# One transformer block: two attention branches, gated merge, convolutional feed-forward

A Trainium2 kernel in Tile, and a series of changes to it. Each change is traced through the code, then its result is given.

The kernel builds a list of matmul steps and runs them in order with `run_step`. Weight blocks are loaded into "raw", split into "hi" and "lo" halves by ScalarE and VectorE, and staged ahead of the step that uses them; each product is three matmuls accumulated in a PSUM bank. Per-head attention work sits in `queue` and is emitted a few items per weight block by `run_queued`, between the matmuls of later steps. Activations live in one pool of [128, 512] tiles with the tag "s", joined after attention by a 14-buffer tag "e". Data dependences and slot releases are ordered by the scheduler; loads issued through `dma` also keep their program order.

## The inputs

The reference program's inputs, by name, type and shape:

~~~text
x: float32 [1, 512, 2048]
norm_mix: float32 [1, 2048]
w_in: float32 [1, 2048, 8704]
a_q_norm: float32 [1, 128]
a_k_norm: float32 [1, 128]
a_sink: float32 [1, 8]
b_q_norm: float32 [1, 128]
b_k_norm: float32 [1, 128]
b_rpb: float32 [1, 8, 15, 31]
w_branch_a: float32 [1, 1024, 2048]
w_branch_b: float32 [1, 1024, 2048]
w_out: float32 [1, 2048, 2048]
norm_ffn: float32 [1, 2048]
w_up: float32 [1, 2048, 11264]
conv_w: float32 [1, 3, 11264]
conv_b: float32 [1, 11264]
w_down: float32 [1, 5632, 2048]
~~~

## The kernel

This version passes the check below.

~~~python
import math
from collections import deque
from contextlib import ExitStack
from functools import partial
import concourse.bass as bass
import concourse.tile as tile
from concourse import mybir
from concourse.masks import make_identity
from concourse._compat import with_exitstack
F32 = mybir.dt.float32
F32R = mybir.dt.float32r
AF = mybir.ActivationFunctionType
ALU = mybir.AluOpType
AX = mybir.AxisListType
PSUM = bass.MemoryType.PSUM
P = 128
D = 2048
S = 512
NT = S // P
KD = D // P
D_FF = 5632
HD = 128
EPS = 1e-6
ISQ = 1.0 / math.sqrt(HD)
SMALLS = (("gffn", 16), ("gqb", 1), ("gkb", 1), ("sink", 8), ("gqa", 128), ("gka", 128),
          ("cos", 256), ("sin", 256), ("mask_a", 384), ("mask_b", 112),
          ("conv_w", 264), ("conv_b", 88))
N_SLOTS, N_P, AHEAD = 60, 8, 400
C_QA, C_KVA, C_QB, C_KB, C_VB, C_GA, C_GB = 0, 1024, 1536, 2560, 3584, 4608, 6656
@with_exitstack
def trunk_kernel(
    ctx: ExitStack,
    tc: tile.TileContext,
    x, x_t, w_in, w_branch_a, w_branch_b, w_out, w_up, w_down,
    norm_mix, small_in, bias_b,
    out,
):
    nc = tc.nc
    pool = lambda name, bufs, **kw: ctx.enter_context(tc.tile_pool(name=name, bufs=bufs, **kw))
    const = pool("const", 1)
    wst = pool("wst", 3)
    big = pool("big", 1)
    tmp = pool("tmp", 1)
    small = pool("small", 4)
    att_ctx = ExitStack()
    attp = lambda name, bufs, **kw: att_ctx.enter_context(tc.tile_pool(name=name, bufs=bufs, **kw))
    att = attp("att", 1)
    banks = {
        "mm": attp("pmm", 4, space=PSUM),
        "at": attp("pat", 3, space=PSUM),
        "tr": attp("ptr", 1, space=PSUM),
    }
    def slot(dt=F32):
        return big.tile([P, S], dt, tag="s", name="s", bufs=N_SLOTS)
    def scratch():
        return tmp.tile([P, S], F32, tag="t", name="t", bufs=4)
    def bank(tag):
        return banks[tag].tile([P, S], F32, tag=tag, name=tag)
    def dma(dst, src):
        tc.keep_in_program_order(nc.sync.dma_start(dst, src))
    def mm(o, l, r, start, stop):
        nc.tensor.matmul(o, l, r, start=start, stop=stop, skip_group_check=True)
    gmix = const.tile([P, KD], F32, tag="gmix", name="gmix")
    dma(gmix, norm_mix)
    warm = const.tile([P, 1], F32, tag="warm", name="warm")
    nc.vector.memset(warm, 0.0)
    nc.scalar.activation(warm, warm, AF.Square)
    ident = const.tile([P, P], F32, tag="ident", name="ident")
    make_identity(nc, ident)
    mhalf = const.tile([P, 16], F32, tag="mhalf", name="mhalf")
    nc.gpsimd.memset(mhalf, -0.5)
    ones = const.tile([P, P], F32, tag="ones", name="ones")
    nc.gpsimd.memset(ones, 1.0)
    nsink = const.tile([P, 8], F32, tag="nsink", name="nsink")
    smalls = const.tile([P, small_in.shape[1]], F32, tag="smalls", name="smalls")
    part, at = {}, 0
    for name, width in SMALLS:
        part[name] = smalls[:, at:at + width]
        at += width
    gffn, gqb, gkb, mb = part["gffn"], part["gqb"], part["gkb"], part["mask_b"]
    gqa, gka, sink_s, ma, cb = part["gqa"], part["gka"], part["sink"], part["mask_a"], part["conv_b"]
    cw = part["conv_w"].rearrange("p (f w) -> p f w", w=3)
    cos_s = part["cos"].rearrange("p (t f) -> p t f", t=NT)
    sin_s = part["sin"].rearrange("p (t f) -> p t f", t=NT)
    def load_smalls():
        dma(smalls, small_in)
        nc.vector.tensor_scalar(nsink, sink_s, -1.0, None, op0=ALU.mult)
    steps, stream, queue = [], [], deque()
    def step(layout, w, cols, acts, evac, k0=0, nk=KD, before=None, pre=None, post=None, rate=2):
        width = sum(n for _, n in cols)
        kpb = 1024 // width
        steps.append((layout, kpb, width, nk, acts, evac, before, pre, post, rate))
        for k in range(0, nk, kpb):
            stream.append((w, k0 + k, kpb, cols))
    staged = deque()
    def stage():
        if not stream:
            return
        w, k, kpb, cols = stream.pop(0)
        raw = wst.tile([P, 1024], F32, tag="raw", name="raw", bufs=3)
        hi = wst.tile([P, 1024], F32R, tag="hi", name="hi", bufs=2)
        lo = wst.tile([P, 1024], F32R, tag="lo", name="lo", bufs=2)
        view, at = raw.rearrange("p (a n) -> p a n", a=kpb), 0
        for c, n in cols:
            dma(
                view[:, :, at:at + n],
                w[k * P:(k + kpb) * P, c:c + n].rearrange("(a p) n -> p a n", p=P))
            at += n
        nc.scalar.copy(hi, raw)
        nc.vector.tensor_tensor(lo, raw, hi.bitcast(F32), ALU.subtract)
        staged.append((hi.rearrange("p (a n) -> p a n", a=kpb),
                       lo.rearrange("p (a n) -> p a n", a=kpb)))
    def run_queued(n):
        with tc.high_priority(offset=AHEAD):
            for _ in range(min(n, len(queue))):
                queue.popleft()()
    def run_step(layout, kpb, width, nk, acts, evac, before, pre, post, rate):
        if pre:
            pre()
        outs = width // P if layout == "f" else NT
        ps = [bank("mm") for _ in range(outs)]
        for kb in range(nk // kpb):
            if before:
                before(kb)
            hi, lo = staged.popleft()
            stage()
            run_queued(rate)
            for o in range(outs):
                for a in range(kpb):
                    k = kb * kpb + a
                    ah, al = acts[k]
                    c = slice(o * P, (o + 1) * P)
                    if layout == "f":
                        lh, ll, rh, rl = hi[:, a, c], lo[:, a, c], ah, al
                    else:
                        lh, ll, rh, rl = ah[:, c], al[:, c], hi[:, a], lo[:, a]
                    dst = ps[o] if layout == "f" else ps[o][:, :width]
                    mm(dst, lh, rh, k == 0, False)
                    mm(dst, lh, rl, False, False)
                    mm(dst, ll, rh, False, k == nk - 1)
        for o in range(outs):
            evac(o, ps[o])
        if post:
            post()
    def split(src, alloc=slot, g=None):
        hi, lo = alloc(F32R), alloc(F32R)
        if g is None:
            nc.scalar.copy(hi, src)
            nc.vector.tensor_tensor(lo, src, hi.bitcast(F32), ALU.subtract)
        else:
            nc.scalar.activation(hi, src, AF.Copy, scale=g)
            nc.vector.scalar_tensor_tensor(
                lo, src, g, hi.bitcast(F32), op0=ALU.mult, op1=ALU.subtract)
        return hi, lo
    def rs_from(ss, n, count):
        nc.vector.tensor_scalar(ss, ss, 1.0 / count, EPS, op0=ALU.mult, op1=ALU.add)
        nc.gpsimd.tensor_tensor(ss, ss, mhalf[:, :n], ALU.pow)
    def square_sum(sums, t, n, src):
        nc.scalar.activation(scratch(), src, AF.Square, accum_out=sums[:, t, n:n + 1])
    def row_factor(name, sums):
        rs = const.tile([P, NT], F32, tag="rs" + name, name="rs")
        nc.vector.tensor_reduce(rs, sums, AX.X, ALU.add)
        rs_from(rs, NT, D)
        b = bank("tr" if "tr" in banks else "mm")
        for t in range(NT):
            dg = scratch()[:, :P]
            nc.vector.tensor_scalar(dg, ident, rs[:, t:t + 1], None, op0=ALU.mult)
            nc.tensor.matmul(b[:, t * P:(t + 1) * P], ones, dg, start=True, stop=True)
        row = const.tile([P, S], F32, tag="row", name="row")
        nc.scalar.copy(row, b)
        return rs, row
    hT, h2T, rows = [], [], {}
    sums_m = const.tile([P, NT, 4], F32, tag="sums", name="sums")
    sums_f = const.tile([P, NT, 4], F32, tag="sums2", name="sums")
    xt = []
    def load_xT(n):
        for k in range(len(xt), len(xt) + n):
            xt.append(slot())
            dma(xt[k], x_t[k * P:(k + 1) * P])
    def first_loads():
        load_xT(1)
        stage()
        load_xT(5)
    def split_hT(kb):
        for k in range(4 * kb, 4 * kb + 4):
            hT.append(split(xt[k], g=gmix[:, k:k + 1]))
        load_xT(min(4, KD - len(xt)))
    def load_rows(kb):
        for i in range(3 * kb, min(3 * kb + 3, 16)):
            n, t = i // NT, i % NT
            xs = slot()
            dma(xs, x[t * P:(t + 1) * P, n * 512:(n + 1) * 512])
            square_sum(sums_m, t, n, xs)
        if kb == 0:
            load_smalls()
        if kb == 6:
            rows["rs"], rows["m"] = row_factor("m", sums_m)
    def head_square(ps, nh, t, sums):
        raw = att.tile([P, 4, HD], F32, tag="qr", name="qr", bufs=5)
        nc.scalar.activation(raw[:, :nh], ps[:, :nh * HD].rearrange("p (h d) -> p h d", d=HD),
                             AF.Copy, scale=rows["rs"][:, t:t + 1])
        sq = scratch().rearrange("p (h d) -> p h d", d=HD)
        nc.scalar.activation(sq[:, :nh], raw[:, :nh], AF.Square)
        rs = sums[:, t, :nh]
        nc.vector.tensor_reduce(rs, sq[:, :nh], AX.X, ALU.add)
        rs_from(rs, nh, HD)
        return raw
    def head_norm(raw, nh, t, sums):
        nc.vector.tensor_tensor(
            raw[:, :nh], raw[:, :nh],
            sums[:, t, :nh].unsqueeze(2).to_broadcast([P, nh, HD]), ALU.mult)
    def rotary(raw, nh, g, t):
        nc.vector.tensor_tensor(
            raw[:, :nh], raw[:, :nh], g.unsqueeze(1).to_broadcast([P, nh, HD]), ALU.mult)
        r4 = raw.rearrange("p h (two f) -> p h two f", two=2)[:, :nh]
        a = scratch().rearrange("p (h two f) -> p h two f", two=2, f=HD // 2)[:, :nh]
        b = scratch().rearrange("p (h two f) -> p h two f", two=2, f=HD // 2)[:, :nh]
        cs = cos_s[:, t].unsqueeze(1).unsqueeze(1).to_broadcast([P, nh, 2, HD // 2])
        sn = sin_s[:, t].unsqueeze(1).unsqueeze(1).to_broadcast([P, nh, 2, HD // 2])
        nc.vector.tensor_tensor(a, r4, cs, ALU.mult)
        nc.vector.tensor_tensor(b, r4, sn, ALU.mult)
        nc.vector.tensor_tensor(r4[:, :, 0], a[:, :, 0], b[:, :, 1], ALU.subtract)
        nc.vector.tensor_tensor(r4[:, :, 1], a[:, :, 1], b[:, :, 0], ALU.add)
    def heads_T(tiles, h, g=None, grid=False):
        b = bank("tr")
        bv = b.rearrange("p (j r c) -> p r j c", j=4, r=8)
        for t in range(NT):
            o = bv[:, 2 * t:2 * t + 2] if grid else b[:, t * P:(t + 1) * P]
            nc.tensor.transpose(o, tiles[t][:, h], ident)
        return split(b, g=g)
    def row_heads(cols, nh, rotate, finish, on_evac=None, then=(), **kw):
        tiles, sums, res = [None] * NT, small.tile([P, NT, 4], F32, tag="rq", name="rq", bufs=3), [None] * nh
        def evac(t, ps):
            if on_evac:
                on_evac(t, ps)
            tiles[t] = head_square(ps, nh, t, sums)
        def rows_of(t):
            head_norm(tiles[t], nh, t, sums)
            if rotate is not None:
                rotary(tiles[t], nh, rotate, t)
        def head(h):
            res[h] = finish(tiles, h)
        def post():
            queue.extend(partial(rows_of, t) for t in range(NT))
            queue.extend(partial(head, h) for h in range(nh))
            queue.extend(then)
        step("t", w_in, cols, hT, evac, post=post, **kw)
        return res
    def v_b(pair, late, **kw):
        raws, res = [], [None] * 2
        def evac(m, ps):
            v = slot()
            nc.scalar.copy(
                v.rearrange("p (j r c) -> p j r c", j=4, r=8),
                ps.rearrange("p (r j c) -> p j r c", j=4, r=8))
            raws.append(v)
        def head(h):
            v = raws[h].rearrange("p (j r c) -> p j r c", j=4, r=8)
            nc.vector.tensor_tensor(
                v, v, rows["m"].rearrange("p (r j c) -> p j r c", j=4, r=8), ALU.mult)
            b = bank("tr")
            for j in range(4):
                nc.tensor.transpose(
                    b[:, j * P:(j + 1) * P], raws[h][:, j * P:(j + 1) * P], ident)
            res[h] = split(b)
        heads = [partial(head, h) for h in range(2)]
        step("f", w_in, [(C_VB + pair * 256, 256)], hT, evac,
             post=None if late else lambda: queue.extend(heads), **kw)
        return res, heads
    def kq_b(pair, v):
        def finish(tiles, h):
            return heads_T(tiles, h, gqb if h < 2 else gkb, grid=True)
        def run(i):
            h = pair * 2 + i
            attention_b(h, res[i], res[2 + i], v[i])
        res = row_heads(
            [(C_QB + pair * 256, 256), (C_KB + pair * 256, 256)], 4, None, finish,
            then=[partial(run, 0), partial(run, 1)])
    def kv_a(**kw):
        vh, vl = [], []
        def evac_v(t, ps):
            if t % 2 == 0:
                vh.append(slot(F32R))
                vl.append(slot(F32R))
            half = slice((t % 2) * 256, (t % 2) * 256 + 256)
            rs = rows["rs"][:, t:t + 1]
            nc.scalar.activation(vh[-1][:, half], ps[:, 256:], AF.Copy, scale=rs)
            nc.vector.scalar_tensor_tensor(
                vl[-1][:, half], ps[:, 256:], rs, vh[-1][:, half].bitcast(F32),
                op0=ALU.mult, op1=ALU.subtract)
        k = row_heads([(C_KVA, 512)], 2, gka, heads_T, on_evac=evac_v, **kw)
        return k, (vh, vl)
    def q_a(half, k, v):
        def run(i):
            h = half * 4 + i
            attention_a(h, res[i], k, v)
        res = row_heads([(C_QA + half * 512, 512)], 4, gqa, heads_T,
                        then=[partial(run, i) for i in range(4)])
    def attention(dst, q, k, v_at, add_bias, sink_h=None, grid=False):
        nm = small.tile([P, 4], F32, tag="nm", name="nm")
        sm = small.tile([P, 4], F32, tag="sm", name="sm")
        pr, spans = [], []
        for j in range(4):
            k0, k1 = max(0, j - 1), min(4, j + 2)
            n = (k1 - k0) * P
            b = bank("at")
            qh, ql = q[0][:, j * P:(j + 1) * P], q[1][:, j * P:(j + 1) * P]
            kh, kl = k[0][:, k0 * P:k1 * P], k[1][:, k0 * P:k1 * P]
            mm(b[:, :n], qh, kh, True, False)
            mm(b[:, :n], qh, kl, False, False)
            mm(b[:, :n], ql, kh, False, True)
            s = att.tile([P, 384], F32, tag="p", name="p", bufs=N_P)
            add_bias(j, k0, n, b[:, :n], s[:, :n])
            nc.vector.tensor_reduce(nm[:, j:j + 1], s[:, :n], AX.X, ALU.max, negate=True)
            pr.append(s)
            spans.append((k0, k1, n))
        if sink_h is not None:
            nc.vector.tensor_scalar(nm, nm, nsink[:, sink_h:sink_h + 1], None, op0=ALU.min)
        for j in range(4):
            n = spans[j][2]
            nc.scalar.activation(
                pr[j][:, :n], pr[j][:, :n], AF.Exp, bias=nm[:, j:j + 1], accum_out=sm[:, j:j + 1])
        if sink_h is not None:
            es = small.tile([P, 4], F32, tag="es", name="es")
            nc.scalar.activation(es, nm, AF.Exp, bias=sink_s[:, sink_h:sink_h + 1])
            nc.vector.tensor_tensor(sm, sm, es, ALU.add)
        rc = small.tile([P, 4], F32, tag="rc", name="rc")
        nc.vector.reciprocal(rc, sm)
        for j in range(4):
            n = spans[j][2]
            nc.scalar.activation(pr[j][:, :n], pr[j][:, :n], AF.Copy, scale=rc[:, j:j + 1])
        acc = bank("at")
        for kt in range(4):
            j0, j1 = max(0, kt - 1), min(4, kt + 2)
            n = (j1 - j0) * P
            b = bank("at")
            for j in range(j0, j1):
                off = (kt - spans[j][0]) * P
                nc.tensor.transpose(
                    b[:, (j - j0) * P:(j - j0 + 1) * P], pr[j][:, off:off + P], ident)
            ph = att.tile([P, 384], F32R, tag="ph", name="ph", bufs=2)
            pl = att.tile([P, 384], F32R, tag="pl", name="pl", bufs=2)
            nc.scalar.copy(ph[:, :n], b[:, :n])
            nc.vector.tensor_tensor(pl[:, :n], b[:, :n], ph[:, :n].bitcast(F32), ALU.subtract)
            vh, vl = v_at(kt)
            o = acc[:, j0 * P:j1 * P]
            mm(o, vh, ph[:, :n], kt == 0, False)
            mm(o, vh, pl[:, :n], False, False)
            mm(o, vl, ph[:, :n], False, kt == 3)
        res = att.tile([P, S], F32, tag="o", name="o", bufs=2)
        if grid:
            nc.scalar.copy(
                res.rearrange("p (r j c) -> p j r c", j=4, r=8),
                acc.rearrange("p (j r c) -> p j r c", j=4, r=8))
        else:
            nc.scalar.copy(res, acc)
        nc.scalar.dma_start(dst, res)
    def attention_b(h, q, k, v):
        bias = att.tile([P, 384], F32, tag="bias", name="bias", bufs=2)
        dma(bias, bias_b[:, h * 384:(h + 1) * 384])
        def add_bias(j, k0, n, ps, s):
            off = (k0 - j + 1) * P
            m0, nt = ((0, 2), (32, 3), (32, 3), (80, 2))[j]
            nc.vector.scalar_tensor_tensor(
                s, ps, ISQ, bias[:, off:off + n], op0=ALU.mult, op1=ALU.add)
            s4 = s.rearrange("p (i r c) -> p i r c", i=nt, c=16)
            msk = mb[:, m0:m0 + nt * 16].rearrange("p (i c) -> p i c", c=16)
            nc.vector.tensor_tensor(
                s4, s4, msk.unsqueeze(2).to_broadcast([P, nt, 8, 16]), ALU.add)
        attention(out_b[h], q, k,
                  lambda kt: (v[0][:, kt * P:(kt + 1) * P], v[1][:, kt * P:(kt + 1) * P]),
                  add_bias, grid=True)
    def attention_a(h, q, k, v):
        g = h // 4
        def add_bias(j, k0, n, ps, s):
            off = (k0 - j + 1) * P
            nc.vector.scalar_tensor_tensor(
                s, ps, ISQ, ma[:, off:off + n], op0=ALU.mult, op1=ALU.add)
        def v_at(kt):
            c = (kt % 2) * 256 + g * P
            return v[0][kt // 2][:, c:c + P], v[1][kt // 2][:, c:c + P]
        attention(out_a[h], q, k[g], v_at, add_bias, sink_h=h)
    dram = pool("dram", 1, space=bass.MemoryType.DRAM)
    out_a = [dram.tile([P, S], F32, name=f"out_a{h}") for h in range(8)]
    out_b = [dram.tile([P, S], F32, name=f"out_b{h}") for h in range(8)]
    v_next, late = v_b(0, True, before=split_hT, pre=first_loads)
    ka, va = kv_a(before=load_rows, then=late)
    q_a(0, ka, va)
    q_a(1, ka, va)
    for pair in range(4):
        kq_b(pair, v_next)
        if pair < 3:
            v_next, _ = v_b(pair + 1, False)
    post = {}
    def end_attention():
        run_queued(len(queue))
        att_ctx.close()
        post["pool"] = pool("post", 1)
        banks.clear()
        banks["mm"] = pool("pmm2", 8, space=PSUM)
    def extra(dt=F32):
        return post["pool"].tile([P, S], dt, tag="e", name="e", bufs=14)
    sga, sgb, merged, oa, ob = {}, {}, [None] * KD, [], []
    def gates(c0, store, base, alloc, **kw):
        def evac(m, ps):
            s = alloc()
            nc.vector.tensor_tensor(s, ps, rows["m"], ALU.mult)
            store[base + m] = s
        step("f", w_in, [(c0 + base * P, 512)], hT, evac, **kw)
    def branch(w, m0, acts, evac, **kw):
        step("f", w, [(m0 * P, 512)], acts, lambda m, ps: evac(m0 + m, ps), nk=8, **kw)
    def evac_a(m, ps):
        s = sga[m]
        nc.scalar.activation(s, s, AF.Sigmoid)
        nc.vector.tensor_tensor(s, ps, s, ALU.mult)
    def evac_b(m, ps):
        s, r = sgb[m], sga[m]
        nc.scalar.activation(s, s, AF.Sigmoid)
        nc.vector.tensor_tensor(s, ps, s, ALU.mult)
        nc.vector.tensor_tensor(r, r, s, ALU.add)
        merged[m] = split(r)
    for blk in range(2):
        gates(C_GA, sga, blk * 4, slot)
    for blk in range(2, 4):
        gates(C_GA, sga, blk * 4, extra, pre=end_attention if blk == 2 else None)
    def split_out(dst, src):
        for o in src:
            t = scratch()
            nc.sync.dma_start(t, o)
            dst.append(split(t))
    for blk in range(4):
        branch(w_branch_a, blk * 4, oa, evac_a, pre=partial(split_out, oa, out_a) if blk == 0 else None)
    for blk in range(4):
        gates(C_GB, sgb, blk * 4, extra if blk == 3 else slot)
    for blk in range(4):
        branch(w_branch_b, blk * 4, ob, evac_b, pre=partial(split_out, ob, out_b) if blk == 0 else None)
    x2 = [[None] * 4 for _ in range(NT)]
    def project_out(n):
        def pre():
            for t in range(NT):
                x2[t][n] = extra() if n < 3 else slot()
                dma(x2[t][n], x[t * P:(t + 1) * P, n * 512:(n + 1) * 512])
        def evac(t, ps):
            nc.vector.tensor_tensor(x2[t][n], ps, x2[t][n], ALU.add)
            square_sum(sums_f, t, n, x2[t][n])
        def post():
            for k in range(4 * n, 4 * n + 4):
                b = bank("mm")
                for t in range(NT):
                    nc.tensor.transpose(
                        b[:, t * P:(t + 1) * P], x2[t][n][:, (k % 4) * P:(k % 4 + 1) * P], ident)
                h2T.append(split(b, g=gffn[:, k:k + 1]))
        step("t", w_out, [(n * 512, 512)], merged, evac, pre=pre, post=post)
    for n in range(4):
        project_out(n)
    def conv(idx, ps):
        o, u = slot(), scratch()
        nc.vector.tensor_tensor(u, ps, rows["f"], ALU.mult)
        nc.scalar.activation(o, u, AF.Identity, bias=cb[:, idx:idx + 1], scale=cw[:, idx, 1:2])
        nc.vector.scalar_tensor_tensor(
            o[:, 1:], u[:, :S - 1], cw[:, idx, 0:1], o[:, 1:], op0=ALU.mult, op1=ALU.add)
        nc.vector.scalar_tensor_tensor(
            o[:, :S - 1], u[:, 1:], cw[:, idx, 2:3], o[:, :S - 1], op0=ALU.mult, op1=ALU.add)
        return o
    def up(c):
        tg, acts = [], []
        def evac_gate(m, ps):
            g = conv(c * 4 + m, ps)
            sg = scratch()
            nc.scalar.activation(sg, g, AF.Sigmoid)
            nc.vector.tensor_tensor(g, g, sg, ALU.mult)
            tg.append(g)
        def evac_val(m, ps):
            v = conv(44 + c * 4 + m, ps)
            nc.vector.tensor_tensor(v, tg[m], v, ALU.mult)
            acts.append(split(v))
        def before(kb):
            if c == 0 and kb == 5:
                rows["f"] = row_factor("f", sums_f)[1]
        step("f", w_up, [(c * 512, 512)], h2T, evac_gate, before=before)
        step("f", w_up, [(D_FF + c * 512, 512)], h2T, evac_val)
        return acts
    def down(c, acts, last):
        for n in range(4):
            def evac(t, ps, n=n):
                nc.vector.tensor_tensor(x2[t][n], ps, x2[t][n], ALU.add)
                if last:
                    nc.sync.dma_start(
                        out[t * P:(t + 1) * P, n * 512:(n + 1) * 512], x2[t][n])
            step("t", w_down, [(n * 512, 512)], acts, evac, k0=c * 4, nk=4)
    chunks = D_FF // 512
    prev = up(0)
    for c in range(1, chunks):
        cur = up(c)
        down(c - 1, prev, False)
        prev = cur
    down(chunks - 1, prev, True)
    for st in steps:
        run_step(*st)
def kernel(**inputs):
    import numpy as np
    import concourse.bacc as bacc
    from concourse.bass_utils import run_bass_kernel_spmd
    a = {k: np.asarray(v) for k, v in inputs.items()}
    f = np.float32
    cols = lambda v: np.ascontiguousarray(v.reshape(-1, P).T)
    rep = lambda v: np.ascontiguousarray(np.broadcast_to(v.reshape(1, -1), (P, v.size)))
    half = HD // 2
    inv = (10000.0 ** (-np.arange(half) * (2.0 / HD))).astype(f)
    ang = (np.arange(S, dtype=f)[:, None] * inv[None, :]).astype(np.float64)
    tab = lambda v: np.ascontiguousarray(
        v.astype(f).reshape(NT, P, half).transpose(1, 0, 2))
    qi, ki = np.arange(P)[:, None], np.arange(384)[None, :] - P
    mask_a = np.where(np.abs(qi - ki) <= 128, 0.0, -1e30).astype(f)
    def col_mask(j, t0, t1):
        qc = 16 * j + np.arange(P)[:, None] % 16
        kc = 16 * t0 + np.arange(16 * (t1 - t0))[None, :]
        cs = np.clip(qc - 8, 0, 48)
        return np.where((kc >= cs) & (kc < cs + 16), 0.0, -1e30)
    mask_b = np.concatenate(
        [col_mask(0, 0, 2), col_mask(1, 0, 3), col_mask(3, 2, 4)], axis=1).astype(f)
    rq, cq = np.arange(P) // 16, np.arange(P) % 16
    dr = np.arange(8)[None, None, :, None] - rq[:, None, None, None] + 7
    dc = np.clip(16 * (np.arange(3)[None, :, None, None] - 1)
                 + np.arange(16)[None, None, None, :] - cq[:, None, None, None] + 15, 0, 30)
    bias_b = a["b_rpb"][0][:, dr, dc].transpose(1, 0, 2, 3, 4).reshape(P, 8 * 384)
    smalls = {
        "gffn": cols(a["norm_ffn"][0]), "gqb": cols(a["b_q_norm"][0]),
        "gkb": cols(a["b_k_norm"][0]), "sink": rep(a["a_sink"][0]),
        "gqa": rep(a["a_q_norm"][0]), "gka": rep(a["a_k_norm"][0]),
        "cos": tab(np.cos(ang)), "sin": tab(np.sin(ang)),
        "mask_a": mask_a, "mask_b": mask_b,
        "conv_w": np.ascontiguousarray(a["conv_w"][0].reshape(3, -1, P).transpose(2, 1, 0)),
        "conv_b": cols(a["conv_b"][0]),
    }
    arrays = {
        "x": a["x"][0], "x_t": a["x"][0].T,
        "w_in": a["w_in"][0], "w_branch_a": a["w_branch_a"][0],
        "w_branch_b": a["w_branch_b"][0], "w_out": a["w_out"][0],
        "w_up": a["w_up"][0], "w_down": a["w_down"][0],
        "norm_mix": cols(a["norm_mix"][0]),
        "small": np.concatenate([
            smalls[name].reshape(P, width) for name, width in SMALLS], axis=1),
        "bias_b": bias_b,
    }
    arrays = {f"in_{k}": np.ascontiguousarray(v) for k, v in arrays.items()}
    nc = bacc.Bacc("TRN2", target_bir_lowering=False, num_devices=1)
    args = [nc.dram_tensor(n, v.shape, mybir.dt.from_np(v.dtype), kind="ExternalInput").ap()
            for n, v in arrays.items()]
    args.append(nc.dram_tensor("out_x", (S, D), F32, kind="ExternalOutput").ap())
    with tile.TileContext(nc, schedule_with_timeline_sim=True) as tc:
        trunk_kernel(tc, *args)
    r = run_bass_kernel_spmd(nc, [arrays], core_ids=[0])
    return r.results[0]["out_x"].reshape(1, S, D)
~~~

## The check

Each version is built for the chip and then run in the instruction-level simulator with its race detector on. The run must end, and the outputs must be finite and agree with the reference within bounds. A version can fail by a data race (a PSUM bank conflict among them), a semaphore race, a deadlock, NaN or inf, wrong values, a read of memory that it has not written, or a refusal by the build. The simulator fills memory that was never written with NaN and refuses most reads of bytes that still belong to an earlier tile. Tile gives a tile its slot at its first write; tiles of one tag take their slots in the order in which the code first writes them, while other ready work may be reordered; a deadlock over slots is found when the kernel is built.

## Change 1, to the kernel above

~~~diff
--- before.py
+++ after.py
@@ -25,7 +25,7 @@
 SMALLS = (("gffn", 16), ("gqb", 1), ("gkb", 1), ("sink", 8), ("gqa", 128), ("gka", 128),
           ("cos", 256), ("sin", 256), ("mask_a", 384), ("mask_b", 112),
           ("conv_w", 264), ("conv_b", 88))
-N_SLOTS, N_P, AHEAD = 60, 8, 400
+N_SLOTS, N_P = 62, 6
 C_QA, C_KVA, C_QB, C_KB, C_VB, C_GA, C_GB = 0, 1024, 1536, 2560, 3584, 4608, 6656
 @with_exitstack
 def trunk_kernel(
@@ -111,9 +111,8 @@
         staged.append((hi.rearrange("p (a n) -> p a n", a=kpb),
                        lo.rearrange("p (a n) -> p a n", a=kpb)))
     def run_queued(n):
-        with tc.high_priority(offset=AHEAD):
-            for _ in range(min(n, len(queue))):
-                queue.popleft()()
+        for _ in range(min(n, len(queue))):
+            queue.popleft()()
     def run_step(layout, kpb, width, nk, acts, evac, before, pre, post, rate):
         if pre:
             pre()
@@ -166,7 +165,7 @@
             dg = scratch()[:, :P]
             nc.vector.tensor_scalar(dg, ident, rs[:, t:t + 1], None, op0=ALU.mult)
             nc.tensor.matmul(b[:, t * P:(t + 1) * P], ones, dg, start=True, stop=True)
-        row = const.tile([P, S], F32, tag="row", name="row")
+        row = const.tile([P, S], F32, tag="row" + name, name="row")
         nc.scalar.copy(row, b)
         return rs, row
     hT, h2T, rows = [], [], {}
@@ -181,10 +180,11 @@
         load_xT(1)
         stage()
         load_xT(5)
+        stage()
+        load_xT(10)
     def split_hT(kb):
         for k in range(4 * kb, 4 * kb + 4):
             hT.append(split(xt[k], g=gmix[:, k:k + 1]))
-        load_xT(min(4, KD - len(xt)))
     def load_rows(kb):
         for i in range(3 * kb, min(3 * kb + 3, 16)):
             n, t = i // NT, i % NT
@@ -196,7 +196,7 @@
         if kb == 6:
             rows["rs"], rows["m"] = row_factor("m", sums_m)
     def head_square(ps, nh, t, sums):
-        raw = att.tile([P, 4, HD], F32, tag="qr", name="qr", bufs=5)
+        raw = att.tile([P, 4, HD], F32, tag="qr", name="qr", bufs=6)
         nc.scalar.activation(raw[:, :nh], ps[:, :nh * HD].rearrange("p (h d) -> p h d", d=HD),
                              AF.Copy, scale=rows["rs"][:, t:t + 1])
         sq = scratch().rearrange("p (h d) -> p h d", d=HD)
@@ -272,7 +272,7 @@
             return heads_T(tiles, h, gqb if h < 2 else gkb, grid=True)
         def run(i):
             h = pair * 2 + i
-            attention_b(h, res[i], res[2 + i], v[i])
+            out_b[h] = attention_b(h, res[i], res[2 + i], v[i])
         res = row_heads(
             [(C_QB + pair * 256, 256), (C_KB + pair * 256, 256)], 4, None, finish,
             then=[partial(run, 0), partial(run, 1)])
@@ -293,10 +293,10 @@
     def q_a(half, k, v):
         def run(i):
             h = half * 4 + i
-            attention_a(h, res[i], k, v)
+            out_a[h] = attention_a(h, res[i], k, v)
         res = row_heads([(C_QA + half * 512, 512)], 4, gqa, heads_T,
                         then=[partial(run, i) for i in range(4)])
-    def attention(dst, q, k, v_at, add_bias, sink_h=None, grid=False):
+    def attention(q, k, v_at, add_bias, sink_h=None, grid=False):
         nm = small.tile([P, 4], F32, tag="nm", name="nm")
         sm = small.tile([P, 4], F32, tag="sm", name="sm")
         pr, spans = [], []
@@ -347,14 +347,14 @@
             mm(o, vh, ph[:, :n], kt == 0, False)
             mm(o, vh, pl[:, :n], False, False)
             mm(o, vl, ph[:, :n], False, kt == 3)
-        res = att.tile([P, S], F32, tag="o", name="o", bufs=2)
+        res = slot()
         if grid:
             nc.scalar.copy(
                 res.rearrange("p (r j c) -> p j r c", j=4, r=8),
                 acc.rearrange("p (j r c) -> p j r c", j=4, r=8))
         else:
             nc.scalar.copy(res, acc)
-        nc.scalar.dma_start(dst, res)
+        return res
     def attention_b(h, q, k, v):
         bias = att.tile([P, 384], F32, tag="bias", name="bias", bufs=2)
         dma(bias, bias_b[:, h * 384:(h + 1) * 384])
@@ -367,9 +367,8 @@
             msk = mb[:, m0:m0 + nt * 16].rearrange("p (i c) -> p i c", c=16)
             nc.vector.tensor_tensor(
                 s4, s4, msk.unsqueeze(2).to_broadcast([P, nt, 8, 16]), ALU.add)
-        attention(out_b[h], q, k,
-                  lambda kt: (v[0][:, kt * P:(kt + 1) * P], v[1][:, kt * P:(kt + 1) * P]),
-                  add_bias, grid=True)
+        return attention(q, k, lambda kt: (v[0][:, kt * P:(kt + 1) * P], v[1][:, kt * P:(kt + 1) * P]),
+                         add_bias, grid=True)
     def attention_a(h, q, k, v):
         g = h // 4
         def add_bias(j, k0, n, ps, s):
@@ -379,10 +378,8 @@
         def v_at(kt):
             c = (kt % 2) * 256 + g * P
             return v[0][kt // 2][:, c:c + P], v[1][kt // 2][:, c:c + P]
-        attention(out_a[h], q, k[g], v_at, add_bias, sink_h=h)
-    dram = pool("dram", 1, space=bass.MemoryType.DRAM)
-    out_a = [dram.tile([P, S], F32, name=f"out_a{h}") for h in range(8)]
-    out_b = [dram.tile([P, S], F32, name=f"out_b{h}") for h in range(8)]
+        return attention(q, k[g], v_at, add_bias, sink_h=h)
+    out_a, out_b = [None] * 8, [None] * 8
     v_next, late = v_b(0, True, before=split_hT, pre=first_loads)
     ka, va = kv_a(before=load_rows, then=late)
     q_a(0, ka, va)
@@ -485,7 +482,7 @@
             def evac(t, ps, n=n):
                 nc.vector.tensor_tensor(x2[t][n], ps, x2[t][n], ALU.add)
                 if last:
-                    nc.sync.dma_start(
+                    nc.scalar.dma_start(
                         out[t * P:(t + 1) * P, n * 512:(n + 1) * 512], x2[t][n])
             step("t", w_down, [(n * 512, 512)], acts, evac, k0=c * 4, nk=4)
     chunks = D_FF // 512
~~~

The change keeps each attention result in a "s" slot instead of DRAM, drops the raised priority of queued work, loads and stages further ahead, and resizes several pools. Two things are to be checked: whether the 62 "s" slots hold hT, sga, out_b and the new oa tiles together during split_out, and whether two blocks staged in first_loads fit the two-buffer hi and lo tags.

At the first `branch` step tag "s" holds 32 hT tiles, 8 of sga, 8 of out_a and 8 of out_b: 56 of 62. `split_out` writes 16 oa tiles, and each out_a tile is free once copied to scratch. With out_b held throughout, the sum would be 32 + 8 + 8 + 16 = 64. But `nc.sync.dma_start(t, o)` is not kept in program order, and no step between the two `split_out` calls takes a "t" tile. The out_b copies are therefore next in that four-buffer tag: the copy of out_b[i] needs only oa[4 + i] split. Before oa[7], three out_b tiles have left: 32 + 8 + 5 + 14 = 59, and its pair makes 61.

`first_loads` stages blocks 0 and 1, filling both hi and both lo buffers. In `run_step`, `popleft` takes block kb and `stage()` emits block kb + 2, whose hi write waits for the matmuls of block kb. Those read block kb, their step's activations and their banks, and nothing of block kb + 2, so this wait closes no circle.

Verdict: it passes the check.

Result: the version passed the check.

## Change 2, to the kernel above

This one passes the check and is taken as given; a later change starts from it.

~~~diff
--- before.py
+++ after.py
@@ -25,7 +25,7 @@
 SMALLS = (("gffn", 16), ("gqb", 1), ("gkb", 1), ("sink", 8), ("gqa", 128), ("gka", 128),
           ("cos", 256), ("sin", 256), ("mask_a", 384), ("mask_b", 112),
           ("conv_w", 264), ("conv_b", 88))
-N_SLOTS, N_P, AHEAD = 60, 8, 400
+N_SLOTS, N_P = 60, 8
 C_QA, C_KVA, C_QB, C_KB, C_VB, C_GA, C_GB = 0, 1024, 1536, 2560, 3584, 4608, 6656
 @with_exitstack
 def trunk_kernel(
@@ -111,9 +111,8 @@
         staged.append((hi.rearrange("p (a n) -> p a n", a=kpb),
                        lo.rearrange("p (a n) -> p a n", a=kpb)))
     def run_queued(n):
-        with tc.high_priority(offset=AHEAD):
-            for _ in range(min(n, len(queue))):
-                queue.popleft()()
+        for _ in range(min(n, len(queue))):
+            queue.popleft()()
     def run_step(layout, kpb, width, nk, acts, evac, before, pre, post, rate):
         if pre:
             pre()
@@ -292,10 +291,15 @@
         return k, (vh, vl)
     def q_a(half, k, v):
         def run(i):
-            h = half * 4 + i
-            attention_a(h, res[i], k, v)
+            behind(attention_a(half * 4 + i, res[i], k, v))
         res = row_heads([(C_QA + half * 512, 512)], 4, gqa, heads_T,
                         then=[partial(run, i) for i in range(4)])
+    pending = []
+    def behind(finish=None):
+        if pending:
+            pending.pop()()
+        if finish:
+            pending.append(finish)
     def attention(dst, q, k, v_at, add_bias, sink_h=None, grid=False):
         nm = small.tile([P, 4], F32, tag="nm", name="nm")
         sm = small.tile([P, 4], F32, tag="sm", name="sm")
~~~

## Change 3, on top of change 2

~~~diff
--- before.py
+++ after.py
@@ -25,7 +25,8 @@
 SMALLS = (("gffn", 16), ("gqb", 1), ("gkb", 1), ("sink", 8), ("gqa", 128), ("gka", 128),
           ("cos", 256), ("sin", 256), ("mask_a", 384), ("mask_b", 112),
           ("conv_w", 264), ("conv_b", 88))
-N_SLOTS, N_P = 60, 8
+N_SLOTS, N_P, AHEAD = 60, 8, 400
+N_SC, N_TR, N_ACC = 1, 2, 1
 C_QA, C_KVA, C_QB, C_KB, C_VB, C_GA, C_GB = 0, 1024, 1536, 2560, 3584, 4608, 6656
 @with_exitstack
 def trunk_kernel(
@@ -47,8 +48,9 @@
     att = attp("att", 1)
     banks = {
         "mm": attp("pmm", 4, space=PSUM),
-        "at": attp("pat", 3, space=PSUM),
-        "tr": attp("ptr", 1, space=PSUM),
+        "sc": attp("psc", N_SC, space=PSUM),
+        "tr": attp("ptr", N_TR, space=PSUM),
+        "acc": attp("pacc", N_ACC, space=PSUM),
     }
     def slot(dt=F32):
         return big.tile([P, S], dt, tag="s", name="s", bufs=N_SLOTS)
@@ -111,8 +113,9 @@
         staged.append((hi.rearrange("p (a n) -> p a n", a=kpb),
                        lo.rearrange("p (a n) -> p a n", a=kpb)))
     def run_queued(n):
-        for _ in range(min(n, len(queue))):
-            queue.popleft()()
+        with tc.high_priority(offset=AHEAD):
+            for _ in range(min(n, len(queue))):
+                queue.popleft()()
     def run_step(layout, kpb, width, nk, acts, evac, before, pre, post, rate):
         if pre:
             pre()
@@ -270,8 +273,7 @@
         def finish(tiles, h):
             return heads_T(tiles, h, gqb if h < 2 else gkb, grid=True)
         def run(i):
-            h = pair * 2 + i
-            attention_b(h, res[i], res[2 + i], v[i])
+            behind(attention_b(pair * 2 + i, res[i], res[2 + i], v[i]))
         res = row_heads(
             [(C_QB + pair * 256, 256), (C_KB + pair * 256, 256)], 4, None, finish,
             then=[partial(run, 0), partial(run, 1)])
@@ -307,7 +309,7 @@
         for j in range(4):
             k0, k1 = max(0, j - 1), min(4, j + 2)
             n = (k1 - k0) * P
-            b = bank("at")
+            b = bank("sc")
             qh, ql = q[0][:, j * P:(j + 1) * P], q[1][:, j * P:(j + 1) * P]
             kh, kl = k[0][:, k0 * P:k1 * P], k[1][:, k0 * P:k1 * P]
             mm(b[:, :n], qh, kh, True, False)
@@ -333,11 +335,13 @@
         for j in range(4):
             n = spans[j][2]
             nc.scalar.activation(pr[j][:, :n], pr[j][:, :n], AF.Copy, scale=rc[:, j:j + 1])
-        acc = bank("at")
+        return partial(attention_out, dst, pr, spans, v_at, grid)
+    def attention_out(dst, pr, spans, v_at, grid):
+        acc = bank("acc")
         for kt in range(4):
             j0, j1 = max(0, kt - 1), min(4, kt + 2)
             n = (j1 - j0) * P
-            b = bank("at")
+            b = bank("tr")
             for j in range(j0, j1):
                 off = (kt - spans[j][0]) * P
                 nc.tensor.transpose(
@@ -371,9 +375,10 @@
             msk = mb[:, m0:m0 + nt * 16].rearrange("p (i c) -> p i c", c=16)
             nc.vector.tensor_tensor(
                 s4, s4, msk.unsqueeze(2).to_broadcast([P, nt, 8, 16]), ALU.add)
-        attention(out_b[h], q, k,
-                  lambda kt: (v[0][:, kt * P:(kt + 1) * P], v[1][:, kt * P:(kt + 1) * P]),
-                  add_bias, grid=True)
+        return attention(
+            out_b[h], q, k,
+            lambda kt: (v[0][:, kt * P:(kt + 1) * P], v[1][:, kt * P:(kt + 1) * P]),
+            add_bias, grid=True)
     def attention_a(h, q, k, v):
         g = h // 4
         def add_bias(j, k0, n, ps, s):
@@ -383,7 +388,7 @@
         def v_at(kt):
             c = (kt % 2) * 256 + g * P
             return v[0][kt // 2][:, c:c + P], v[1][kt // 2][:, c:c + P]
-        attention(out_a[h], q, k[g], v_at, add_bias, sink_h=h)
+        return attention(out_a[h], q, k[g], v_at, add_bias, sink_h=h)
     dram = pool("dram", 1, space=bass.MemoryType.DRAM)
     out_a = [dram.tile([P, S], F32, name=f"out_a{h}") for h in range(8)]
     out_b = [dram.tile([P, S], F32, name=f"out_b{h}") for h in range(8)]
@@ -398,6 +403,7 @@
     post = {}
     def end_attention():
         run_queued(len(queue))
+        behind()
         att_ctx.close()
         post["pool"] = pool("post", 1)
         banks.clear()
@@ -489,7 +495,7 @@
             def evac(t, ps, n=n):
                 nc.vector.tensor_tensor(x2[t][n], ps, x2[t][n], ALU.add)
                 if last:
-                    nc.sync.dma_start(
+                    dma(
                         out[t * P:(t + 1) * P, n * 512:(n + 1) * 512], x2[t][n])
             step("t", w_down, [(n * 512, 512)], acts, evac, k0=c * 4, nk=4)
     chunks = D_FF // 512
@@ -552,7 +558,7 @@
     args = [nc.dram_tensor(n, v.shape, mybir.dt.from_np(v.dtype), kind="ExternalInput").ap()
             for n, v in arrays.items()]
     args.append(nc.dram_tensor("out_x", (S, D), F32, kind="ExternalOutput").ap())
-    with tile.TileContext(nc, schedule_with_timeline_sim=True) as tc:
+    with tile.TileContext(nc) as tc:
         trunk_kernel(tc, *args)
     r = run_bass_kernel_spmd(nc, [arrays], core_ids=[0])
     return r.results[0]["out_x"].reshape(1, S, D)
~~~

The change splits attention in two, runs each head's attention_out after the next head's scores, regroups the PSUM banks, and orders the output stores with other dma calls. Two things are to be checked: whether the N_P "p" tiles hold two heads' probabilities until the deferred attention_out reads them, and whether the last pending attention_out is emitted before att_ctx.close.

`behind(attention_b(...))` evaluates `attention` first, which writes four "p" tiles; only then does `pending.pop()()` emit the previous head's `attention_out`. Two heads hold 4 + 4 = 8 tiles, and N_P is 8. The transposes in `attention_out` are the last readers of `pr`, so the next head finds four free. PSUM is 4 + 1 + 2 + 1 = 8 banks. The one "sc" bank is read by `add_bias` before the next score is written, and "acc" is copied to `res` before the next `attention_out`.

`kq_b(3)` queues 4 + 4 + 2 = 10 items, and the first gate step takes two per block over eight blocks, so both `run` calls happen there. The last head's `attention_out` stays pending. `end_attention` calls `run_queued(len(queue))`, then `behind()`, which pops and calls it, then `att_ctx.close()`. All sixteen stores precede `split_out`.

A final store under `dma` waits only for sums whose weights were loaded ahead of it.

Verdict: it passes the check.

Result: the version passed the check.

## Change 4, on top of change 1

~~~diff
--- before.py
+++ after.py
@@ -420,17 +420,15 @@
         gates(C_GA, sga, blk * 4, slot)
     for blk in range(2, 4):
         gates(C_GA, sga, blk * 4, extra, pre=end_attention if blk == 2 else None)
-    def split_out(dst, src):
-        for o in src:
-            t = scratch()
-            nc.sync.dma_start(t, o)
-            dst.append(split(t))
+    split_a = lambda: oa.extend(
+        split(o, extra if h < 3 else slot) for h, o in enumerate(out_a))
     for blk in range(4):
-        branch(w_branch_a, blk * 4, oa, evac_a, pre=partial(split_out, oa, out_a) if blk == 0 else None)
+        branch(w_branch_a, blk * 4, oa, evac_a, pre=split_a if blk == 0 else None)
     for blk in range(4):
         gates(C_GB, sgb, blk * 4, extra if blk == 3 else slot)
+    split_b = lambda: ob.extend(split(o) for o in out_b)
     for blk in range(4):
-        branch(w_branch_b, blk * 4, ob, evac_b, pre=partial(split_out, ob, out_b) if blk == 0 else None)
+        branch(w_branch_b, blk * 4, ob, evac_b, pre=split_b if blk == 0 else None)
     x2 = [[None] * 4 for _ in range(NT)]
     def project_out(n):
         def pre():
@@ -482,7 +480,7 @@
             def evac(t, ps, n=n):
                 nc.vector.tensor_tensor(x2[t][n], ps, x2[t][n], ALU.add)
                 if last:
-                    nc.scalar.dma_start(
+                    dma(
                         out[t * P:(t + 1) * P, n * 512:(n + 1) * 512], x2[t][n])
             step("t", w_down, [(n * 512, 512)], acts, evac, k0=c * 4, nk=4)
     chunks = D_FF // 512
@@ -545,7 +543,7 @@
     args = [nc.dram_tensor(n, v.shape, mybir.dt.from_np(v.dtype), kind="ExternalInput").ap()
             for n, v in arrays.items()]
     args.append(nc.dram_tensor("out_x", (S, D), F32, kind="ExternalOutput").ap())
-    with tile.TileContext(nc, schedule_with_timeline_sim=True) as tc:
+    with tile.TileContext(nc) as tc:
         trunk_kernel(tc, *args)
     r = run_bass_kernel_spmd(nc, [arrays], core_ids=[0])
     return r.results[0]["out_x"].reshape(1, S, D)
~~~

The change splits out_a and out_b directly into oa and ob, places three heads of oa in "e" tiles, moves the output stores to dma, and drops the timeline-sim scheduling option. Two things are to be checked: whether the 14 "e" buffers cover the sga tiles and six oa tiles together, and whether the 62 "s" slots cover hT, sga, out_b and the remaining oa tiles.

The third and fourth gate steps put sga[8] to sga[15] in "e", eight tiles. `split(o, extra if h < 3 else slot)` adds three pairs, so 8 + 6 = 14 of 14. These six are last read by the four branch steps, after which the last gate block takes 4 and x2 for n below 3 takes 12, as the sga and sgb tiles are freed by `evac_b`.

When head 3 of oa is written, tag "s" holds 32 hT, 8 sga, 8 out_b and 5 out_a tiles, 53. Each head adds two and frees its out_a tile, so the counts before release are 55, 56, 57, 58 and 59: under 62. After the branch steps release oa, twelve sgb tiles give 32 + 8 + 8 + 12 = 60. In `project_out`, merged 32, h2T 24 and the four x2 tiles of n = 3 also make 60, so no program-ordered load waits on a later one. The final stores wait on sums whose weights were staged earlier.

Verdict: it passes the check.

Result: the version passed the check.

## Change 5, on top of change 4

~~~diff
--- before.py
+++ after.py
@@ -333,7 +333,7 @@
         for kt in range(4):
             j0, j1 = max(0, kt - 1), min(4, kt + 2)
             n = (j1 - j0) * P
-            b = bank("at")
+            b = bank("tr")
             for j in range(j0, j1):
                 off = (kt - spans[j][0]) * P
                 nc.tensor.transpose(
@@ -347,7 +347,7 @@
             mm(o, vh, ph[:, :n], kt == 0, False)
             mm(o, vh, pl[:, :n], False, False)
             mm(o, vl, ph[:, :n], False, kt == 3)
-        res = slot()
+        res = att.tile([P, S], F32, tag="o", name="o", bufs=2)
         if grid:
             nc.scalar.copy(
                 res.rearrange("p (r j c) -> p j r c", j=4, r=8),
~~~

The change puts the probability transposes in the "tr" bank and allocates each attention result from the att pool's two-buffer "o" tag. Two things are to be checked: whether the "o" tiles kept in out_a and out_b stay valid until split_a and split_b read them, and whether the single "tr" bank can rotate among attention, heads_T and v_b.

Each head now writes `res = att.tile([P, S], F32, tag="o", name="o", bufs=2)` and returns it into out_a or out_b. The only reader is `split_a` or `split_b`, in steps after all attention. Heads 0 and 1 take both "o" buffers, so head 2's copy out of `acc` waits for `split_a`. Heads 2, 3 and 4 then keep their `acc`, filling all three "at" banks, and head 5's first score matmul has none.

The "tr" bank itself rotates: each user fills it and reads it before the next in code order. But the "tr" tiles of head 5 precede those of `heads_T` for `kq_b(0)`, so those splits stop, and so do the "s" tiles of `v_b(1)` behind them. `v_b(1)` keeps two of four "mm" banks. `kq_b(1)` needs four and gets two, its matmuls stop, and hi and raw fill.

The gate weights lie behind those blocks. `split_a` must write "e" tiles that follow the gates' sga tiles, so it never runs and both "o" buffers stay held.

Verdict: it deadlocks.

Result: the version deadlocked.

~~~text
DeadlockException: Deadlock detected!
Tile o_1545 (needed by I-1546, InstTensorCopy from kernel.py::356) is waiting for a slot of tag 'o' (without tag= or offset=, a tile's tag is its name) of pool 'att' (bufs=2); all of that tag's slots are held by o_1337, o_1426.
Tile at_2044 (needed by I-2045, InstMatmult from kernel.py::62) is waiting for a slot of tag 'at' (without tag= or offset=, a tile's tag is its name) of pool 'pat' (bufs=3); all of that tag's slots are held by at_1502, at_1591, at_1997.
Tile hi_2625 (needed by I-2629, InstTensorCopy from kernel.py::109) is waiting for a slot of tag 'hi' (without tag= or offset=, a tile's tag is its name) of pool 'wst' (bufs=2); all of that tag's slots are held by hi_2519, hi_2568.
[cut]
~~~

## Change 6, on top of change 4

~~~diff
--- before.py
+++ after.py
@@ -25,7 +25,8 @@
 SMALLS = (("gffn", 16), ("gqb", 1), ("gkb", 1), ("sink", 8), ("gqa", 128), ("gka", 128),
           ("cos", 256), ("sin", 256), ("mask_a", 384), ("mask_b", 112),
           ("conv_w", 264), ("conv_b", 88))
-N_SLOTS, N_P = 62, 6
+N_SLOTS, N_P, AHEAD = 60, 8, 400
+N_SC, N_TR, N_ACC = 1, 2, 1
 C_QA, C_KVA, C_QB, C_KB, C_VB, C_GA, C_GB = 0, 1024, 1536, 2560, 3584, 4608, 6656
 @with_exitstack
 def trunk_kernel(
@@ -165,7 +166,7 @@
             dg = scratch()[:, :P]
             nc.vector.tensor_scalar(dg, ident, rs[:, t:t + 1], None, op0=ALU.mult)
             nc.tensor.matmul(b[:, t * P:(t + 1) * P], ones, dg, start=True, stop=True)
-        row = const.tile([P, S], F32, tag="row" + name, name="row")
+        row = const.tile([P, S], F32, tag="row", name="row")
         nc.scalar.copy(row, b)
         return rs, row
     hT, h2T, rows = [], [], {}
@@ -180,11 +181,10 @@
         load_xT(1)
         stage()
         load_xT(5)
-        stage()
-        load_xT(10)
     def split_hT(kb):
         for k in range(4 * kb, 4 * kb + 4):
             hT.append(split(xt[k], g=gmix[:, k:k + 1]))
+        load_xT(min(4, KD - len(xt)))
     def load_rows(kb):
         for i in range(3 * kb, min(3 * kb + 3, 16)):
             n, t = i // NT, i % NT
@@ -196,7 +196,7 @@
         if kb == 6:
             rows["rs"], rows["m"] = row_factor("m", sums_m)
     def head_square(ps, nh, t, sums):
-        raw = att.tile([P, 4, HD], F32, tag="qr", name="qr", bufs=6)
+        raw = att.tile([P, 4, HD], F32, tag="qr", name="qr", bufs=5)
         nc.scalar.activation(raw[:, :nh], ps[:, :nh * HD].rearrange("p (h d) -> p h d", d=HD),
                              AF.Copy, scale=rows["rs"][:, t:t + 1])
         sq = scratch().rearrange("p (h d) -> p h d", d=HD)
@@ -480,7 +480,7 @@
             def evac(t, ps, n=n):
                 nc.vector.tensor_tensor(x2[t][n], ps, x2[t][n], ALU.add)
                 if last:
-                    dma(
+                    nc.sync.dma_start(
                         out[t * P:(t + 1) * P, n * 512:(n + 1) * 512], x2[t][n])
             step("t", w_down, [(n * 512, 512)], acts, evac, k0=c * 4, nk=4)
     chunks = D_FF // 512
@@ -543,7 +543,7 @@
     args = [nc.dram_tensor(n, v.shape, mybir.dt.from_np(v.dtype), kind="ExternalInput").ap()
             for n, v in arrays.items()]
     args.append(nc.dram_tensor("out_x", (S, D), F32, kind="ExternalOutput").ap())
-    with tile.TileContext(nc) as tc:
+    with tile.TileContext(nc, schedule_with_timeline_sim=True) as tc:
         trunk_kernel(tc, *args)
     r = run_bass_kernel_spmd(nc, [arrays], core_ids=[0])
     return r.results[0]["out_x"].reshape(1, S, D)
~~~

The change sets N_SLOTS to 60 and N_P to 8, restores the incremental xT loads and the shared "row" tag, and returns output stores and scheduling to their earlier form. Two things are to be checked: whether 60 "s" slots hold hT, sga, out_a, out_b and oa at split_a's peak, and whether rows["m"] has its last read before rows["f"] takes the single "row" buffer.

When `split_a` reaches head 3, tag "s" holds 32 hT, 8 sga, 8 out_b and 5 out_a tiles, 53. Each remaining head adds a pair and then frees its out_a tile, so the largest count is 59 of 60. The twelve sgb tiles come once oa is released: 32 + 8 + 8 + 12 = 60. `project_out(3)` also reaches 32 + 24 + 4 = 60. Inside attention, hT 32, out_a 8, out_b 6, q and k 8 and v 4 leave room for the next result at 59. Loading xt in groups of 1, 5, 4, 4 and 2 always supplies the four tiles `split_hT` reads.

The single "row" buffer first holds `rows["m"]`, read by the v_b heads and by the gate evacuations, the last of them in the fourth `C_GB` step. `row_factor("f", sums_f)` is emitted in block 5 of the first `w_up` step, after all of these. Its copy waits for readers that are earlier in the code, and `conv` reads `rows["f"]` only at evacuation, after block 5.

Verdict: it passes the check.

Result: the version passed the check.

## Change 7, on top of change 4

~~~diff
--- before.py
+++ after.py
@@ -433,7 +433,7 @@
     def project_out(n):
         def pre():
             for t in range(NT):
-                x2[t][n] = extra() if n < 3 else slot()
+                x2[t][n] = slot()
                 dma(x2[t][n], x[t * P:(t + 1) * P, n * 512:(n + 1) * 512])
         def evac(t, ps):
             nc.vector.tensor_tensor(x2[t][n], ps, x2[t][n], ALU.add)
~~~

The change allocates every x2 tile from the "s" slots instead of taking those with n below 3 from the "e" tag. Two things are to be checked: whether the 62 "s" slots suffice for merged, h2T and x2 through project_out, and whether the program-ordered x2 loads can get their slots without holding back weight loads needed to release merged.

Merged holds 32 "s" tiles, last read by the matmuls of `project_out(3)`. Each `project_out(n)` writes four x2 tiles in `pre` and eight h2T tiles in `post`, none read for the last time before the feed-forward. Through x2 of n = 2 the tag holds 32 + 4 + 8 + 4 + 8 + 4 = 60. The h2T tiles of n = 2 and x2 of n = 3 bring the demand to 72 against 62.

Staging is two blocks ahead, so weight blocks 0 and 1 of `project_out(3)` load before its x2 tiles. Their matmuls, k = 0 to 3, free eight merged tiles, and h2T of n = 2 completes: 24 + 12 + 24 = 60. Two x2 loads of n = 3 fit, and the third finds 62 of 62 held.

`dma` keeps loads in program order, and block 2 of those weights is emitted after the x2 loads. It cannot issue, so the matmuls from k = 4 on have no weights and 24 merged tiles stay held. The third x2 load waits for exactly those tiles: the circle is closed.

Verdict: it deadlocks.

Result: the version deadlocked.

~~~text
DeadlockException: Deadlock detected!
Tile s_8748 (needed by I-8749, InstDMACopy from kernel.py::60) is waiting for a slot of tag 's' (without tag= or offset=, a tile's tag is its name) of pool 'big' (bufs=62); all of that tag's slots are held by s_7515, s_7516, s_7522, s_7523, s_7529, s_7530, s_7536, s_7537, s_7667, s_7668, s_7674, s_7675, s_7681, s_7682, s_7688, s_7689, s_7819, s_7820, s_7826, s_7827, s_7833, s_7834, s_7840, s_7841, s_7844, s_7846, s_7848, s_7850, s_8113, s_8114, s_8122, s_8123, s_8131, s_8132, s_8140, s_8141, s_8144, s_8146, s_8148, s_8150, s_8413, s_8414, s_8422, s_8423, s_8431, s_8432, s_8440, s_8441, s_8444, [cut]
If the tiles on a line above must be live at the same time, raise bufs= for their tag or give some of them another tag.
  line 546, in kernel: with tile.TileContext(nc) as tc:
~~~

## Change 8, on top of change 3

~~~diff
--- before.py
+++ after.py
@@ -433,17 +433,15 @@
         gates(C_GA, sga, blk * 4, slot)
     for blk in range(2, 4):
         gates(C_GA, sga, blk * 4, extra, pre=end_attention if blk == 2 else None)
-    def split_out(dst, src):
-        for o in src:
-            t = scratch()
-            nc.sync.dma_start(t, o)
-            dst.append(split(t))
+    split_a = lambda: oa.extend(
+        split(o, extra if h < 3 else slot) for h, o in enumerate(out_a))
     for blk in range(4):
-        branch(w_branch_a, blk * 4, oa, evac_a, pre=partial(split_out, oa, out_a) if blk == 0 else None)
+        branch(w_branch_a, blk * 4, oa, evac_a, pre=split_a if blk == 0 else None)
     for blk in range(4):
         gates(C_GB, sgb, blk * 4, extra if blk == 3 else slot)
+    split_b = lambda: ob.extend(split(o) for o in out_b)
     for blk in range(4):
-        branch(w_branch_b, blk * 4, ob, evac_b, pre=partial(split_out, ob, out_b) if blk == 0 else None)
+        branch(w_branch_b, blk * 4, ob, evac_b, pre=split_b if blk == 0 else None)
     x2 = [[None] * 4 for _ in range(NT)]
     def project_out(n):
         def pre():
~~~

The change removes the DMA into scratch and splits out_a and out_b directly into oa and ob, with three heads of oa in "e" tiles. Two things are to be checked: whether the out_a and out_b tiles lie in memory that the engines used by split can read, and whether the 14 "e" buffers cover the sga and oa tiles live together.

In the version it starts from, `out_a` and `out_b` are lists of `dram.tile([P, S], F32, ...)` from a pool opened with `space=bass.MemoryType.DRAM`. Each head reaches them by `nc.scalar.dma_start(dst, res)`, and `split_out` used a DMA to bring them into a scratch tile. The new `split_a` passes the DRAM tile itself as `src` to `split`. With `g` None, the first instruction there is `nc.scalar.copy(hi, src)`. The Trainium skill's page on ScalarE activation tables gives that engine SBUF or PSUM operands, and here the source is neither. The build therefore refuses the copy for h = 0, the first one `split_a` emits.

The "e" count itself holds: eight sga tiles plus three pairs of oa make 14 of 14. It is never put to use.

`split_b` carries the same fault with `out_b`. Its step comes after the branch-a and `C_GB` gate steps, and `run_step` traces steps in order, so `split_a` in the first branch step is met first.

Verdict: the build refuses it.

Result: the version was refused by the build.

~~~text
AssertionError: assertion failed: matches!(ap.space(py)?, MemoryType::SB | MemoryType::PSUM)
  line 121, in run_step: pre()
  line 436, in <lambda>: split_a = lambda: oa.extend(
  line 437, in <genexpr>: split(o, extra if h < 3 else slot) for h, o in enumerate(out_a))
  line 150, in split: nc.scalar.copy(hi, src)
~~~
